# A change to a kernel

A Trainium2 kernel in raw Bass. Each change is traced through the code before it is run; then its result is given, and at the end why.

## The inputs

From the reference program:

~~~python
D_MODEL = 2048
BATCH = 1
SEQ = 256
DEPTH = 2
W_CONV = D_MODEL // 2
HEAD_DIM = 64
N_Q_HEADS = (D_MODEL // 2) // HEAD_DIM
N_KV_HEADS = N_Q_HEADS // 4
GQA_GROUP = N_Q_HEADS // N_KV_HEADS
W_ATT = N_Q_HEADS * HEAD_DIM
W_KV = N_KV_HEADS * HEAD_DIM
W_MIX = W_CONV + W_ATT
IN_SPLITS = [W_CONV, W_CONV, W_CONV, W_ATT, W_KV, W_KV, W_ATT]
W_IN = sum(IN_SPLITS)
CONV_WIDTH = 31
CONV_PAD = CONV_WIDTH // 2
WINDOW = 128
BLK = 128
NUM_BUCKETS = 32
MAX_DISTANCE = 128
PLE_DIM = 256
EPS = 1e-6
NEG = -1e30
N_MIXERS = 2
BLOCK = 128
NEG_INF = -1e30
RMS_EPS = 1e-6
FOX_HEAD_DIM = 64
FOX_HEADS = D_MODEL // FOX_HEAD_DIM
FOX_WIDTH = FOX_HEADS * FOX_HEAD_DIM
FOX_IN = 4 * FOX_WIDTH + FOX_HEADS
SWA_HEAD_DIM = 64
SWA_Q_HEADS = D_MODEL // SWA_HEAD_DIM
SWA_KV_HEADS = SWA_Q_HEADS // 8
SWA_GROUP = SWA_Q_HEADS // SWA_KV_HEADS
SWA_WINDOW = 128
SWA_WIDTH = SWA_Q_HEADS * SWA_HEAD_DIM
SWA_KV_WIDTH = SWA_KV_HEADS * SWA_HEAD_DIM
ROPE_THETA = 500000.0
def setup_inputs(seed=0):
    out = dict(first_inputs(seed))
    for name, value in second_inputs(seed + 1).items():
        if name != "x":
            out[name + "_2"] = value
    return out
def setup_inputs(seed=0):
    import zlib
    import numpy as np
    out = dict(_drawn_inputs(seed))
    spreads = {}
    factors = {'norm_g': 5.873,
     'conv_b': 4.519,
     'cln_g': 7.49,
     'cln_b': 8.0,
     'sink': 8.0,
     'pe_g': 4.456,
     'norm_g_2': 6.484,
     'swa_sinks_2': 35.066,
     'final_g_2': 7.501}
    for name, (base, spread) in spreads.items():
        noise = np.random.default_rng([zlib.crc32(name.encode()), seed]).standard_normal(out[name].shape)
        drawn = base * np.exp(spread * noise) if base else spread * noise
        out[name] = __import__('jax').numpy.asarray(drawn.astype(out[name].dtype))
    for name, factor in factors.items():
        out[name] = (out[name] * factor).astype(out[name].dtype)
    return out
~~~

## The kernel

This version passes the check below. Parts that the changes do not touch are left out, as marked.

~~~python
from contextlib import ExitStack, contextmanager
import numpy as np
import concourse.bass as bass
from concourse import mybir
F32 = mybir.dt.float32
F32R = mybir.dt.float32r
ALU = mybir.AluOpType
ACT = mybir.ActivationFunctionType
AX = mybir.AxisListType
P = 128
S = 256
D = 2048
KT = D // P
NB = S // P
CH = 512
CT = CH // P
RING = 4
PK = 2
PIECES = KT // PK
AHEAD = 3
HD = 64
GH = CH // HD
# ... lines 23 to 27 left out
TAPS = 31
PAD = TAPS // 2
SP_ = S + 2 * PAD
NDVE = CC
# ... lines 32 to 37 stand in the diff
C_VAL, C_GLU, C_Z, C_Q, C_KV, C_GATE = 0, 2, 4, 6, 8, 9
PER = {
    "fox": dict(
        act_step=8, att_done=8, bias_in=48, dve_step=16, gate_act=1, gemm_done=32, gemm_free=4,
        masked=1, maxed=1, mb_free=1, normed=8, o_ready=2, ob_free=1, operand_ready=1, ot_done=2,
        ot_used=1, pool_step=1, pt_done=8, s_free=8, scored=8, t_free=8, w_rounded=32, w_split=32,
        w_used=32, weights_ready=8, y_rounded=1),
    "swa": dict(
        act_step=9, att_done=8, dve_step=20, gate_act=1, gemm_done=16, gemm_free=2, keys_in=48,
# ... lines 47 to 52 left out
class Tally:
# ... lines 54 to 58 left out
    def inc(self, name, by=1):
        self.n[name] = self.n.get(name, 0) + by
        self.latest = name
        return self.sems[name], by
    def dma(self, name):
        self.n[name] = self.n.get(name, 0) + 16
        return self.sems[name], 16
    def again(self, name, back=0):
        v = self.n.get(name, 0) - back
        if v < 1:
            raise ValueError(f"a wait for {v} {name}")
        for reg, per in self.loops:
            if per.get(name):
                v = reg * per[name] + v
        return self.sems[name], v
    def see(self, name, by=1):
        self.skip(name, by)
        return self.again(name)
    def own(self):
        return self.again(self.latest)
    def skip(self, name, by=1):
        self.n[name] = self.n.get(name, 0) + by
    @contextmanager
    def loop(self, eng, name, turns):
        before = dict(self.n)
# ... lines 84 to 99 left out
def two_blocks(nc, x, p, norm_g, w_in, conv_w, conv_b, cln_g, cln_b, sink, rel_bias, w_out, w_pe, pe_g,
               w_pg, final_g, norm_g_2, fox_w_in_2, fox_b_f_2, fox_w_out_2, swa_w_in_2, swa_sinks_2,
               swa_w_out_2, final_g_2, ident_c, tri_c, onehot_c, band_c, masks_c, rope_c, rot_c, out):
    depth = w_in.shape[0]
    per_layer = 11 + 4 + 4 + 4
    with ExitStack() as ctx:
        def sb(name, shape, dt=F32):
            return ctx.enter_context(nc.sbuf_tensor(name, [P] + shape, dt))
        def bank(name, n=1):
# ... lines 109 to 122 left out
        gate = sb("gate", [CT, S])
# ... lines 124 to 131 left out
        ones = sb("ones", [P])
# ... lines 133 to 162 left out
        vec_rows = cacc[:, 0, 0:P]
        cvec_rows = cacc[0:3 * depth * CC, 1, 0:P]
        conv_rows = cacc[0:depth * TAPS, 2:6, :].rearrange("p a b -> p (a b)")
        G = [bank("g0", 2)[:, :], bank("g1", 2)[:, :]]
        AA = bank("att", 4)
        SB, TB, OB, MB = (AA[:, i * CH:(i + 1) * CH] for i in range(4))
        ACC = {0: G[0], 1: G[1], "S": AA[:, 0:2 * CH], "O": AA[:, 2 * CH:4 * CH]}
        def x_bank(g, n):
            return ((G[1][:, (n // 2) * CH:(n // 2 + 1) * CH], (SB, TB)[n // 2])[g % 2])[:, (n % 2) * S:(n % 2 + 1) * S]
        rel_d = nc.dram_tensor("rel_scratch", [16, REL], F32, kind="Internal").ap()
        ck_d = nc.dram_tensor("ck_scratch", [FH, S], F32, kind="Internal").ap()
# ... lines 174 to 180 stand in the diff
            keys_ready keys_swapped q_swapped turned_zero keys_out keys_in sig_ready
            f_done f_used lf_step lf_turned lf_by_token lf_ln cum_done cum_used ck_ready ck_out roped rope_used q_ready
            out_scaled out_done rows_turned rows_copied row_new row_sq row_half row_done gain_in q_roped ones_set vec_turned vec_done lf_done
            x_rounded y_rounded p_rounded masked ln_centred conv_gated keys_roped waited""".split()
# ... lines 185 to 201 left out
        HP = PIECES // 2
# ... lines 203 to 207 left out
        def _(sp):
            t = Tally(sems, PER)
            piece = [0]
            def load(src):
# ... lines 212 to 217 left out
                dst = stage[:, slot, 0:int(np.prod(src.shape[1:]))]
                dst = dst.rearrange("p (k n) -> p k n", k=src.shape[1])
                if len(src.shape) == 4:
                    for i in range(2):
                        sp.dma_start(dst[:, :, i * S:(i + 1) * S], src[:, :, i, :]).then_inc(*t.dma(f"w_loaded{slot}"))
                else:
                    sp.dma_start(dst, src).then_inc(*t.dma(f"w_loaded{slot}"))
            def chunk(w, col, order=INORDER, before=None):
                for n, i in enumerate(order):
                    if before and n in before:
                        before[n]()
                    load(w(PK * i, PK * i + PK, col))
# ... lines 230 to 240 stand in the diff
            def consts():
                L = lambda ap: ap.rearrange("l (k p) -> (l k) p", p=P)
                one = lambda ap: ap.rearrange("(k p) -> k p", p=P)
                at = depth * KT
                for src in (L(pe_g), one(final_g), L(norm_g_2), one(final_g_2)):
                    fetch(vec_rows[at:at + src.shape[0], :], src)
                    at += src.shape[0]
                for i, src in enumerate((conv_b, cln_g, cln_b)):
                    n = depth * CC
# ... lines 250 to 258 left out
            for l in range(depth):
                def bias(g):
                    sp_src = bass.AP(tensor=rel_d.tensor, offset=rel_d.offset + g * GH * REL,
                                     ap=[[1, P], [REL, GH], [1, CM]])
                    sp.dma_start(cm[:, :, :], sp_src).then_inc(*t.dma("bias_in"))
                def bias0():
                    sp.wait_ge(*t.again("rel_out"))
# ... lines 266 to 271 left out
                    sp.sem_inc(sems["waited"], 1)
                    bias(1)
                wi = lambda a, b, c: win[:, l, a:b, c * CH:(c + 1) * CH]
                vg = win[:, l, :, 0:2 * WC].rearrange("p k (h n c) -> p k h n c", h=2, c=S)
# ... lines 276 to 282 stand in the diff
                        before = {4: bias1}
                    if n < 4:
                        chunk(lambda a, b, n: vg[:, a:b, :, n, :], n, before=before)
                    else:
                        chunk(wi, c, before=before)
                t.skip("maxed")
                for c in range(4):
                    load(wpe[:, l, :, c * CH:(c + 1) * CH])
# ... lines 291 to 298 left out
            def fox_bias(g):
# ... lines 300 to 303 left out
                src = ck_d.rearrange("(g c) s -> g c s", c=GH)[g]
                for i, b in enumerate((0, 0, 1)):
                    sp.dma_start(cm[:, :, i * P:(i + 1) * P], row_to_partitions(src[:, b * P:(b + 1) * P], P)).then_inc(*t.dma("bias_in"))
# ... lines 307 to 329 left out
            def swa_keys(g):
# ... lines 331 to 334 left out
                for i in range(2):
                    sp.dma_start(kk[i * HD:(i + 1) * HD, 0, 0:S], k_d[g]).then_inc(*t.dma("keys_in"))
                sp.dma_start(v[:, :, 0:HD], v_d.rearrange("(b p) (g e) -> p g b e", p=P, e=HD)[:, g]).then_inc(*t.dma("keys_in"))
# ... lines 338 to 346 left out
            def gain_rows():
                sp.wait_ge(*t.again("w_used", 9))
                sp.sem_inc(sems["waited"], 1)
                sp.dma_start(row_gain, row_to_partitions(final_g_2, P)).then_inc(*t.dma("gain_in"))
# ... lines 351 to 355 left out
            for b in range(NB):
                for at, end in ((0, CH), (CH, 3 * CH)):
                    sp.wait_ge(*t.see("out_scaled"))
                    sp.sem_inc(sems["waited"], 1)
                    sp.dma_start(out[0, b * P:(b + 1) * P, at:end], ROW[b][:, at:end]).then_inc(*t.dma("out_done"))
# ... lines 361 to 376 left out
        def _(pe):
            t = Tally(sems, PER)
            piece = [0]
            def gemm_piece(kind, acc, xh, xl, i, order, first, last, slots, halves=False):
# ... lines 381 to 383 left out
                for n in range(PK):
# ... lines 385 to 397 left out
                    if kind in ("N", "KV"):
                        width = CH if kind == "N" else S
                        for b in range(NB):
                            for m, (w, xx) in enumerate(terms):
                                at = b * CH if kind == "N" else CH + b * S
# ... lines 403 to 422 left out
            def chunk(kind, x_, parity, work=None, ready=False, order=INORDER, pieces=PIECES, begin=True, end=True, back=1, halves=False):
                xh, xl = x_
                if begin:
# ... lines 426 to 429 left out
                    if parity == "O":
                        pe.wait_ge(*t.again("ob_free"))
                        pe.wait_ge(*t.again(misc_reader[0]))
# ... lines 433 to 439 stand in the diff
            XY = ((a_hi, a_lo), (b_hi, b_lo))
            misc_reader = ["vec_done"]
            def taken():
                pe.wait_ge(*t.again("gemm_free", 1))
            def stats(sums=1):
# ... lines 445 to 493 left out
            def turn(kind, i):
                def go():
                    pe.wait_ge(*t.again("t_free"))
                    pe.wait_ge(*t.see("normed", 2))
                    for j in (2 * i, 2 * i + 1):
                        for n, (kb, qb) in enumerate(tiles(kind)):
                            c, _ = score_cols(kind, qb)
# ... lines 501 to 505 left out
            def attend(kind, values):
                def go():
# ... lines 508 to 512 left out
                    for i in range(GH // 2):
                        dst, at = (OB, MB)[i // 2], (i % 2) * S
                        for kb in range(NB):
                            n = [x[0] for x in pairs].index(kb)
                            first = pairs[n][1]
                            for j in (2 * i, 2 * i + 1):
                                mm = pe.matmul(dst[half(j):half(j) + HD, at + first * P:at + S], values(j, kb),
# ... lines 520 to 523 left out
                    t.skip("mb_free")
                    misc_reader[0] = "mb_free"
                return go
            def heads(kind, values, at=0, extra=()):
# ... lines 528 to 546 stand in the diff
                pe.transpose(MB[:, 0:n], vec_rows[0:n, :], ident[0:n, :][:, 0:n]).then_inc(*t.inc("gains_turned"))
                t.skip("gains_done")
            def turn_consts():
                pe.wait_ge(*t.see("consts_in", 16 * CONSTS))
                pe.wait_ge(*t.again("gains_done"))
                pe.wait_ge(*t.again("h_new"))
                pe.transpose(MB[:, 0:P], vec_rows, ident[:, :])
                n = cvec_rows.shape[0]
                pe.transpose(MB[:, P:P + n], cvec_rows, ident[0:n, :][:, 0:n])
                n = depth * TAPS
                for c in range(CC):
                    mm = pe.transpose(OB[:, c * n:(c + 1) * n], conv_rows[:, c * P:(c + 1) * P], ident[0:n, :][:, 0:n])
                mm.then_inc(*t.inc("vec_turned"))
# ... lines 560 to 570 stand in the diff
                def turn_p():
                    pe.wait_ge(*t.see("p_in", 16))
                    pe.wait_ge(*t.again(misc_reader[0]))
                    misc_reader[0] = "p_split"
# ... lines 575 to 603 left out
                    return lambda j: keys(j)[:, g * S:(g + 1) * S]
                def values1(g):
                    return lambda j, kb: v[:, kb, (2 * g + j // 4) * HD:(2 * g + j // 4 + 1) * HD]
                def keys_there():
# ... lines 608 to 614 stand in the diff
                chunk("KV", A, p0)
                chunk("T", A, p1)
                chunk("T", A, p0, work=score_slots("full", keys1(0), (4, 10), keys_there))
                chunk("T", A, p1, work=heads("full", values1(0), 6))
                chunk("T", A, p0, work=score_slots("full", keys1(1), (3, 6, 9, 12), taken))
                chunk("T", A, p1, work=heads("full", values1(1), 6))
                chunk("T", A, p0)
# ... lines 622 to 624 left out
                for c in range(4):
                    chunk("T", B, (p1, p0)[c % 2], ready=c == 0, order=ATT_HALF, pieces=HP, back=1 if c else 3,
                          work={1: {3: [ln_sum(0)]}, 2: {2: [ln_sum(1)], 6: [ln_spread]}}.get(c))
                for c in range(4):
                    chunk("T", B, (p1, p0)[c % 2], ready=c == 0, order=CONV_HALF, pieces=HP,
                          work={1: [stats()], 6: [spread_rs()]} if c == 2 else None)
# ... lines 631 to 633 left out
            A, B = XY if depth % 2 == 0 else XY[::-1]
# ... lines 635 to 646 left out
            def turn_lf():
                pe.wait_ge(*t.see("consts2_in", 16 * 5))
# ... lines 649 to 708 left out
            work = heads("causal", swa_values, 7)
# ... lines 710 to 721 left out
        def _(dve):
            t = Tally(sems, PER)
            def split():
                if not t.loops and t.n["w_split"] >= RING + TOTAL:
                    return
                slot = t.n["w_split"] % RING
                dve.wait_ge(*t.see("w_rounded"))
                dve.tensor_tensor(w_lo[:, slot, :], stage[:, slot, :], w_hi[:, slot, :].bitcast(F32), ALU.subtract).then_inc(*t.inc("w_split"))
            def chunk(hooks=None, pieces=PIECES):
                for i in range(pieces):
                    split()
                    for step in (hooks or {}).get(i, ()):
                        step()
            def evac(parity, how, pieces=PIECES):
                def go():
                    dve.wait_ge(*t.see("gemm_done", pieces))
                    dve.wait_ge(*t.again("gemm_free"))
                    how(g4(parity))
                return go
            def scaled(dst, k=1.0):
                def how(g):
                    dve.wait_ge(*t.own())
                    dve.scalar_tensor_tensor(out=dst, in0=g, scalar=k, in1=spread(rs[:, 0:S], 0, CT),
                                                op0=ALU.mult, op1=ALU.mult).then_inc(*t.inc("gemm_free"))
                return how
            def keys_values():
                def how(g):
                    dve.wait_ge(*t.own())
                    dve.tensor_tensor(kk[:, 0, :].rearrange("p (j s) -> p j s", j=2), g[:, 0:2, :],
                                         spread(rs[:, 0:S], 0, 2), ALU.mult).then_inc(*t.inc("dve_step"))
                    for b in range(NB):
                        dve.tensor_scalar(v[:, b, 0:S], g[:, 2 + b, :], rs[:, S + b:S + b + 1], None, ALU.mult).then_inc(*t.inc("gemm_free" if b else "dve_step"))
                return how
            def var():
                def go():
                    dve.wait_ge(*t.see("stat_done"))
                    dve.wait_ge(*t.own())
                    dve.tensor_scalar(rs[:, S:], MB[:, 0:NB], 1.0 / D, EPS, ALU.mult, ALU.add).then_inc(*t.inc("var_ready"))
# ... lines 760 to 770 left out
                    dve.tensor_tensor(s_[:, 0:2, :], s_[:, 0:2, :], s_[:, 2:4, :], ALU.add).then_inc(*t.inc("dve_step"))
# ... lines 772 to 775 left out
                        dve.tensor_tensor(s_[:, 0, :], s_[:, 0, :], s_[:, 1, :], ALU.add).then_inc(*t.inc("dve_step"))
# ... lines 777 to 779 left out
            def low(dst, g, gain):
                def go():
                    for k in range(4 * g, 4 * g + 4):
                        dve.wait_ge(*t.see("x_rounded"))
                        dve.scalar_tensor_tensor(out=dst[1][:, k, :], in0=h[:, k, :], scalar=gain(k),
                                                 in1=dst[0][:, k, :].bitcast(F32), op0=ALU.mult,
                                                 op1=ALU.subtract).then_inc(*t.inc("operand_ready" if k % 4 == 3 else "dve_step"))
# ... lines 787 to 806 left out
            def with_sink(sink_ap):
                def go():
                    dve.wait_ge(*t.own())
                    s8 = spread(sink_ap, 1, NB)
                    dve.tensor_tensor(top[:, :, :], mx[:, :, :], s8, ALU.max).then_inc(*t.inc("dve_step"))
                    dve.wait_ge(*t.own())
                    dve.tensor_scalar(nbias[:, :, :], top[:, :, :], -1.0, None, ALU.mult).then_inc(*t.inc("dve_step"))
                    dve.tensor_tensor(es[:, :, :], s8, top[:, :, :], ALU.subtract).then_inc(*t.inc("maxed"))
# ... lines 815 to 822 left out
                        dve.tensor_tensor(d, d, es[:, 4 * lot:4 * lot + 4, :], ALU.add).then_inc(*t.inc("dve_step"))
# ... lines 824 to 833 left out
            def gated():
                dve.wait_ge(*t.see("gate_act"))
                dve.wait_ge(*t.own())
                for lot, src in enumerate((OB, MB)):
                    dve.wait_ge(*t.again("att_done", 4 * (1 - lot)))
                    dve.tensor_tensor(gate[:, 2 * lot:2 * lot + 2, :], gate[:, 2 * lot:2 * lot + 2, :],
                                         src[:, :].rearrange("p (j s) -> p j s", j=2), ALU.mult).then_inc(*t.inc("mb_free" if lot else "ob_free"))
            def low_of(src, dst_hi, dst_lo):
                def go():
                    dve.wait_ge(*t.see("y_rounded"))
                    dve.tensor_tensor(dst_lo, src, dst_hi.bitcast(F32), ALU.subtract).then_inc(*t.inc("operand_ready"))
                return go
            def x_new(g):
                def go():
                    if g % 2 == 0:
                        dve.tensor_copy(h[:, 4 * g:4 * g + 4, :], g4(1)).then_inc(*t.inc("h_new"))
                    else:
                        for n, src in enumerate((SB, TB)):
                            k = 4 * g + 2 * n
                            dve.tensor_copy(h[:, k:k + 2, :], src[:, :].rearrange("p (j s) -> p j s", j=2)).then_inc(
                                *t.inc("h_new" if n else "dve_step"))
                return go
            def consts():
                dve.wait_ge(*t.see("vec_turned"))
                dve.tensor_copy(gains[:, depth:, :], MB[:, depth * KT:P].rearrange("p (a k) -> p a k", k=KT)).then_inc(*t.inc("dve_step"))
                dve.tensor_copy(cvec[:, :, :, :], MB[:, P:P + 3 * depth * CC].rearrange("p (a l c) -> p a l c", a=3, l=depth)).then_inc(*t.inc("dve_step"))
                dve.tensor_copy(cw[:, :, :, :], OB[:, 0:CC * depth * TAPS].rearrange("p (c l k) -> p c l k", c=CC, l=depth)).then_inc(*t.inc("vec_done"))
                dve.wait_ge(*t.see("rel_ready"))
                dve.wait_ge(*t.see("consts_in", 16 * CONSTS))
                dve.tensor_tensor(relt, SB[0:16, :], band, ALU.add).then_inc(*t.inc("rel_bias_done"))
                dve.wait_ge(*t.own())
                dve.tensor_tensor(both_gains[:, :], gains[:, 4, :], gains[:, 5, :], ALU.mult).then_inc(*t.inc("dve_step"))
                t.skip("glu_zeroed")
# ... lines 867 to 892 stand in the diff
            for l in range(depth):
                (a_hi_, a_lo_), (b_hi_, b_lo_) = (XY, XY[::-1])[l % 2]
                p0, p1 = l % 2, 1 - l % 2
                def val_glu(n):
                    def how(g):
                        dve.wait_ge(*t.own())
                        for d, src, event in ((glu[:, 2 * n:2 * n + 2, PAD:PAD + S], g[:, 0:2, :], "dve_step"),
                                              (gate[:, 2 * (n % 2):2 * (n % 2) + 2, :], g[:, 2:4, :], "gemm_free")):
                            dve.scalar_tensor_tensor(out=d, in0=src, scalar=1.0, in1=spread(rs[:, 0:S], 0, 2),
                                                     op0=ALU.mult, op1=ALU.mult).then_inc(*t.inc(event))
                    return how
                def glu_mul(n):
                    def go():
                        dve.wait_ge(*t.see("gate_act"))
                        dve.wait_ge(*t.own())
                        d = glu[:, 2 * n:2 * n + 2, PAD:PAD + S]
                        dve.tensor_tensor(d, d, gate[:, 2 * (n % 2):2 * (n % 2) + 2, :], ALU.mult).then_inc(*t.inc("glu_done"))
                        dve.wait_ge(*t.own())
                    return go
# ... lines 912 to 920 left out
                def taps(first, n):
                    def go():
                        for m in range(first, first + n):
# ... lines 924 to 926 left out
                            src = glu[:, c, k:k + S]
# ... lines 928 to 938 left out
                def conv_chunk(hooks, counts, pieces=PIECES, ahead=None, after=None):
# ... lines 940 to 948 left out
                def p_low():
                    dve.wait_ge(*t.see("p_rounded"))
                    dve.tensor_tensor(pe_lo[:, :, :], MB[:, :].rearrange("p (k s) -> p k s", k=2),
                                         pe_hi[:, :, :].bitcast(F32), ALU.subtract).then_inc(*t.inc("p_split"))
                if l:
                    tail.setdefault(7, []).append(var())
                chunk(tail)
                at = 2 if l else 3
                conv_chunk({at: [lambda: dve.wait_ge(*t.again("glu_zeroed")), take_rs, evac(p0, val_glu(0))], at + 1: [glu_mul(0)]}
# ... lines 958 to 965 stand in the diff
                    def bias_there():
                        dve.wait_ge(*t.see("bias_in", 16))
                    hooks = {}
                    for j in range(GH):
                        hooks.setdefault((1, 2, 4, 5)[j // 2], []).append(biased("full", j, bias_there, 1 if g else 2))
                    hooks[6] = [with_sink(sinks[:, l * 16 + g * GH:l * 16 + (g + 1) * GH])]
                    return hooks
                def normed_heads():
# ... lines 974 to 985 stand in the diff
                t.skip("gemm_free", 4)
                def centre(s):
                    if s == 0:
# ... lines 989 to 997 left out
                        dve.tensor_tensor(sq[:, 0:n, :], sq[:, 0:n, :], sq[:, n:2 * n, :], ALU.add).then_inc(*t.inc("dve_step"))
                        dve.wait_ge(*t.own())
                    dve.tensor_tensor(mean[:, :], sq[:, 0, :], sq[:, 1, :], ALU.add).then_inc(*t.inc("ln_sum"))
                def ln_var():
                    dve.wait_ge(*t.see("ln_bc"))
                    dve.wait_ge(*t.own())
                    dve.tensor_scalar(rs2[:, S:], SB[:, S:S + NB], 1.0 / WC, EPS, ALU.mult, ALU.add).then_inc(*t.inc("ln_used"))
                def ln_scale(s):
# ... lines 1006 to 1009 left out
                    dve.tensor_tensor(d, d, spread(SB[:, 0:S], 0, 4), ALU.mult).then_inc(*t.inc("ln_scaled"))
# ... lines 1011 to 1020 left out
                def add_h(parity, g):
# ... lines 1022 to 1025 left out
                    return evac(parity, how, HP)
                def h_low(g):
                    return low_of(h[:, 4 * g:4 * g + 4, :], a_hi_[:, 4 * g:4 * g + 4, :], a_lo_[:, 4 * g:4 * g + 4, :])
                def e_gain(g):
                    def go():
                        dve.wait_ge(*t.own())
                        for k in range(4 * g, 4 * g + 4):
# ... lines 1033 to 1039 stand in the diff
                chunk({0: halves(conv_gate)[1:] + [add_h(p1, 2)], 1: halves(conv_low)[:1], 2: halves(conv_low)[1:]}, HP)
                chunk({0: [add_h(p0, 3)], 1: [add_squares(0)], 2: [add_squares(1)]}, HP)
                chunk({0: [add_h(p1, 0)], 1: [h_low(0)], 2: [add_squares(2)], 3: [add_squares(3)]}, HP)
                chunk({0: [add_h(p0, 1)], 1: [h_low(1)], 2: [var()]}, HP)
                chunk({0: [take_rs, add_h(p1, 2)], 1: [h_low(2)], 2: [e_gain(0)], 3: [e_gain(1)]}, HP)
                def add_e(g):
                    def go():
                        t.skip("gemm_done", PIECES)
                        dve.wait_ge(*t.see("gemm_free"))
                        dve.wait_ge(*t.own())
                        dve.tensor_tensor(gate[:, :, :], gate[:, :, :], ue[:, 4 * g:4 * g + 4, :], ALU.mult).then_inc(*t.inc("dve_step"))
                        dve.wait_ge(*t.own())
                        d = h[:, 4 * g:4 * g + 4, :]
                        dve.tensor_tensor(d, d, gate[:, :, :], ALU.add).then_inc(*t.inc("h_new"))
# ... lines 1054 to 1060 left out
                tail = {0: [add_e(3)], 2: [low((b_hi_, b_lo_), 3, next_gain)], 3: [add_squares(3, i, sums) for i in range(sums)]}
            A, B = XY if depth % 2 == 0 else XY[::-1]
            def gained(g):
                def go():
                    for k in range(4 * g, 4 * g + 4):
                        dve.scalar_tensor_tensor(out=h[:, k, :], in0=h[:, k, :], scalar=gains[:, 4, k:k + 1], in1=rs2[:, 0:S],
                                                 op0=ALU.mult, op1=ALU.mult).then_inc(*t.inc("dve_step"))
# ... lines 1068 to 1071 left out
                dve.tensor_scalar(rs2[:, S:], MB[:, 0:NB], 1.0 / D, EPS, ALU.mult, ALU.add).then_inc(*t.inc("dve_step"))
                dve.tensor_scalar(rs[:, S:], MB[:, NB:2 * NB], 1.0 / D, None, ALU.mult).then_inc(*t.inc("dve_step"))
# ... lines 1074 to 1076 left out
                dve.tensor_tensor(rs[:, S:], rs[:, S:], mx[:, 0, :], ALU.mult).then_inc(*t.inc("dve_step"))
# ... lines 1078 to 1083 left out
                dve.tensor_copy(rs2[:, 0:S], MB[:, S:2 * S]).then_inc(*t.inc("dve_step"))
# ... lines 1085 to 1089 left out
            def forget():
                dve.wait_ge(*t.see("gemm_done"))
                dve.wait_ge(*t.own())
                dve.tensor_tensor(lf_rows, OB[0:FH, 0:S], rs[0:FH, 0:S], ALU.mult).then_inc(*t.inc("dve_step"))
                dve.wait_ge(*t.see("consts2_in", 16 * 5))
                dve.wait_ge(*t.own())
                dve.tensor_scalar(lf_rows, lf_rows, bf, None, ALU.add).then_inc(*t.inc("dve_step"))
# ... lines 1097 to 1099 left out
                dve.tensor_scalar(lf_rows, lf_rows, 0.0, None, ALU.min).then_inc(*t.inc("dve_step"))
            def log_f():
                dve.wait_ge(*t.see("lf_ln"))
                dve.wait_ge(*t.own())
                dve.tensor_tensor(lf_rows, lf_rows, lf_scratch, ALU.subtract).then_inc(*t.inc("lf_done"))
            def lf_by_token():
                dve.wait_ge(*t.see("lf_turned"))
                dve.tensor_copy(ck[:, :, 1, :], OB[:, S:S + NB * FH].rearrange("p (b h) -> p b h", b=NB)).then_inc(*t.inc("lf_by_token"))
            def sums_out():
                dve.wait_ge(*t.see("cum_done"))
                dve.tensor_copy(ck[:, :, 0, :], OB[:, 0:NB * FH].rearrange("p (b h) -> p b h", b=NB)).then_inc(*t.inc("dve_step"))
                dve.tensor_scalar(nck, OB[0:FH, S:2 * S], -1.0, None, ALU.mult).then_inc(*t.inc("cum_used"))
            chunk({0: [take_rs2, forget, evac(0, scaled(q[:, :, :], QSCALE)), log_f], 2: [gained(0)], 3: [lf_by_token],
                   4: [gained(1)], 5: [sums_out], 6: [gained(2)], 7: [gained(3)]})
            def fox_attention(g):
# ... lines 1115 to 1119 left out
                def fox_max():
                    dve.wait_ge(*t.own())
                    cq = ck[:, :, 0, part(g, GH)].rearrange("p b h -> p h b")
                    dve.tensor_tensor(top[:, :, :], mx[:, :, :], cq, ALU.add).then_inc(*t.inc("dve_step"))
                    dve.wait_ge(*t.own())
                    dve.tensor_tensor(nbias[:, :, :], cq, top[:, :, :], ALU.subtract).then_inc(*t.inc("maxed"))
# ... lines 1126 to 1159 left out
                dve.tensor_tensor(x_, x_, spread(rope[:, 0, :], 0, 2), ALU.mult).then_inc(*t.inc("dve_step"))
# ... lines 1161 to 1164 left out
                    dve.tensor_scalar(rope[base:base + 8, 1, :], rope[base:base + 8, 1, :], -1.0, None, ALU.mult).then_inc(*t.inc("dve_step"))
# ... lines 1166 to 1168 left out
                dve.tensor_tensor(turned[:, :, :], turned[:, :, :], spread(rope[:, 1, :], 0, CT), ALU.mult).then_inc(*t.inc("dve_step"))
                dve.tensor_tensor(q[:, :, :], q[:, :, :], spread(rope[:, 0, :], 0, CT), ALU.mult).then_inc(*t.inc("dve_step"))
# ... lines 1171 to 1192 left out
            def row_add(parity, c, blocks=range(NB), pieces=PIECES, event="gemm_done"):
                def go():
                    for b in blocks:
                        if b == blocks[0]:
                            dve.wait_ge(*t.see(event, pieces))
                        d = ROW[b][:, c * CH:(c + 1) * CH]
                        dve.tensor_tensor(d, d, G[parity][:, b * CH:(b + 1) * CH], ALU.add).then_inc(*t.inc("gemm_free" if b else "row_new"))
                return go
            def row_times(c, blocks=range(NB), event="dve_step"):
                def go():
                    for b in blocks:
                        d = ROW[b][:, c * CH:(c + 1) * CH]
                        dve.tensor_tensor(d, d, row_gain[:, c * CH:(c + 1) * CH], ALU.mult).then_inc(*t.inc(event))
# ... lines 1206 to 1212 left out
                    dve.tensor_tensor(mx[:, 0, :], den[:, 1, :] if i == 0 else mx[:, 0, :], den[:, i, :], ALU.add).then_inc(*t.inc("dve_step"))
                    dve.wait_ge(*t.own())
                dve.tensor_scalar(mx[:, 0, :], mx[:, 0, :], 1.0 / D, EPS, ALU.mult, ALU.add).then_inc(*t.inc("dve_step"))
# ... lines 1216 to 1238 left out
        def _(act):
            t = Tally(sems, PER)
            def fetch(dst, src, name):
                act.dma_start(dst, src).then_inc(*t.dma(name))
            def rounded():
# ... lines 1244 to 1251 left out
                act.copy(w_hi[:, slot, :], stage[:, slot, :]).then_inc(*t.inc("w_rounded"))
            def chunk(hooks=None, pieces=PIECES):
                for i in range(pieces):
                    rounded()
                    for step in (hooks or {}).get(i, ()):
                        step()
# ... lines 1258 to 1260 left out
                def go():
                    for k in range(4 * g, 4 * g + 4):
                        f_(dst[0][:, k, :], h[:, k, :], ACT.Copy, "x_rounded", scale=gain(k))
                return go
            def square(g, src, first=True):
                def go():
                    act.wait_ge(*t.again("ssq_done", 1))
                    f_((gate, turned)[g % 2][:, :, :], src[:, 4 * g:4 * g + 4, :], ACT.Square, "sq_done")
                    t.skip("ssq_done")
                return go
            def two_squares(g):
                def go():
                    for i in range(2):
                        act.wait_ge(*t.again("ssq_done", 1))
                        for n in range(4):
                            k = 4 * g + n
                            f_((gate, turned)[i][:, n, :], h[:, k, :], ACT.Square, "sq_done" if n == 3 else "act_step",
                               scale=gains[:, 4, k:k + 1] if i else 1.0)
                        t.skip("ssq_done")
# ... lines 1280 to 1282 left out
            XY = ((a_hi, a_lo), (b_hi, b_lo))
# ... lines 1284 to 1297 left out
            def copy_turned(kind, heads_):
                n = (4 if kind == "full" else 3) * P
                def go():
                    for j in heads_:
                        act.wait_ge(*t.see("pt_done"))
                        act.copy(uw[:, j, 0:n], (TB, SB)[j % 2][:, 0:n]).then_inc(*t.inc("t_free"))
                return go
            def gate_silu(chunks):
                def go():
                    act.wait_ge(*t.see("gemm_free", chunks))
                    f_(gate[:, :, :], gate[:, :, :], ACT.Silu, "gate_act")
                return go
            def high_of(src, dst, event, n=1):
                def go():
# ... lines 1312 to 1341 stand in the diff
                p0, p1 = l % 2, 1 - l % 2
                act.wait_ge(*t.again("p_turned") if l else t.again("ones_set"))
                fetch(p_in[:, :, :], p[l, 0].rearrange("(b s) d -> s b d", s=P), "p_in")
                def glu_sig(n):
                    def go():
                        act.wait_ge(*t.see("gemm_free"))
                        d = gate[:, 2 * (n % 2):2 * (n % 2) + 2, :]
                        f_(d, d, ACT.Sigmoid, "gate_act")
                    return go
                def p_high():
                    act.wait_ge(*t.see("p_turned"))
                    act.copy(pe_hi[:, :, :], MB[:, :].rearrange("p (k s) -> p k s", k=2)).then_inc(*t.inc("p_rounded"))
# ... lines 1354 to 1358 left out
                    def go():
                        act.wait_ge(*t.see("gemm_free"))
                        f_(z[s], z[s], ACT.Silu, "az_act")
                    return go
                def ln_squares(s):
                    def go():
                        act.wait_ge(*t.see("ln_centred"))
                        f_(glu[:, 4 * s:4 * s + 4, PAD:PAD + S], cacc[:, 4 * s:4 * s + 4, :], ACT.Square, "ln_sq")
                    return go
                def conv_silu(s):
                    def go():
                        act.wait_ge(*t.see("ln_scaled"))
                        for c in range(4 * s, 4 * s + 4):
                            f_(cacc[:, c, :], cacc[:, c, :], ACT.Silu, "conv_act" if c % 4 == 3 else "act_step",
                               scale=cvec[:, 1, l, c:c + 1], bias=cvec[:, 2, l, c:c + 1])
                    return go
                def take_e(c):
                    def go():
                        act.wait_ge(*t.see("gemm_done"))
                        act.wait_ge(*t.again("gemm_free"))
                        act.copy(ue[:, 4 * c:4 * c + 4, :], g4((p1, "S", "O", p0)[c])).then_inc(*t.inc("gemm_free"))
# ... lines 1380 to 1405 left out
                def gate_sig(c):
                    src = g4((p1, p0)[c % 2])
                    def go():
                        act.wait_ge(*t.see("gemm_done", PIECES))
                        act.wait_ge(*t.again("gemm_free"))
                        act.wait_ge(*t.again("ssq_done"))
                        act.wait_ge(*t.own())
                        f_(gate[:, :, :], src, ACT.Sigmoid, "gemm_free")
# ... lines 1414 to 1422 left out
                for g in range(3):
                    chunk({0: [gate_sig(g)], 2: [h_wait, squares(g)], 4: [high(B, g, next_gain)]})
                tail = {0: [gate_sig(3)], 1: [h_wait, high(B, 3, next_gain)], 2: [squares(3)]}
            A, B = XY if depth % 2 == 0 else XY[::-1]
# ... lines 1427 to 1469 left out
            def copy_rows(g):
                def go():
                    act.wait_ge(*t.see("rows_turned"))
                    for b, src in enumerate((SB, TB)):
                        act.copy(ROW[b][:, g * CH:(g + 1) * CH], src[:, :]).then_inc(*t.inc("rows_copied" if b else "act_step"))
# ... lines 1475 to 1496 left out
                def go():
                    for b in range(NB):
                        act.wait_ge(*t.see("gemm_free" if b else "row_new"))
                        act.wait_ge(*t.own())
                        f_(turned[:, 2 * b:2 * b + 2, :].rearrange("p a s -> p (a s)"), ROW[b][:, c * CH:(c + 1) * CH],
                           ACT.Square, "row_sq", accum_out=den[:, c, b:b + 1])
# ... lines 1503 to 1508 left out
            for b in range(NB):
# ... lines 1510 to 1512 left out
                act.activation(d, d, ACT.Copy, scale=rs[:, S + b:S + b + 1]).then_inc(*t.inc("act_step"))
                act.wait_ge(*t.own())
                act.dma_start(out[0, b * P:(b + 1) * P, 3 * CH:], d).then_inc(*t.dma("out_done"))
        @block.gpsimd
        def _(pool):
            t = Tally(sems, PER)
            w = P // len(PRIMED)
            for i, (name, n) in enumerate(PRIMED.items()):
                end = P if name == "ones_set" else (i + 1) * w
                pool.memset(ones[:, i * w:end], 1.0).then_inc(sems[name], n)
            pool.memset(minus_half[:, :], -0.5).then_inc(*t.inc("pool_step"))
            pool.wait_ge(*t.own())
            def inverse_root(x_, diagonal, event, name):
                pool.wait_ge(*t.see(event))
                pool.tensor_tensor(x_, x_, spread(minus_half[:, 0], 0, NB), ALU.pow).then_inc(*t.inc("pool_step"))
# ... lines 1528 to 1535 left out
            for x_ in (rs2[:, S:], rs[:, S:]):
                pool.tensor_tensor(x_, x_, spread(minus_half[:, 0], 0, NB), ALU.pow).then_inc(*t.inc("pool_step"))
            pool.wait_ge(*t.own())
            pool.tensor_tensor(rs[:, S:], rs[:, S:], rs2[:, S:], ALU.mult).then_inc(*t.inc("pool_step"))
            pool.tensor_tensor(diag2[:, :, :], spread(ident[:, :], 0, NB), spread(rs2[:, S:], 1, P), ALU.mult).then_inc(*t.inc("pool_step"))
# ... lines 1541 to 1599 left out
~~~

## The check

Each version is built for the chip and then run in the instruction-level simulator with its race detector on. The run must end, and the outputs must be finite and agree with the reference within bounds. A version can fail by a data race, a semaphore race, a deadlock, NaN or inf, wrong values, a read of memory that it has not written, or a refusal by the build. The simulator fills memory that was never written with NaN and refuses most reads of bytes that still belong to an earlier tile.

## Change 1, to the kernel above

~~~diff
--- before.py
+++ after.py
@@ -32,6 +32,7 @@
 CONSTS = 14
 REL = 512
 APART = 240
+WARM = 9
 REL0 = S - 1
 CM = 3 * P
 FH = 32
@@ -174,7 +175,7 @@
         k_d = nc.dram_tensor("k_scratch", [4, HD, S], F32, kind="Internal").ap()
         v_d = nc.dram_tensor("v_scratch", [S, 4 * HD], F32, kind="Internal").ap()
         names = """w_rounded w_split w_used gemm_free operand_ready
-            dve_step act_step pool_step x_in0 x_in1 x_in2 x_in3 gains_in gains_turned gains_done x_turned consts_in consts2_in tables_in rel_ready rel_out rel_bias_done
+            dve_step act_step pool_step x_in0 x_in0b x_in1 x_in2 x_in3 x_kept gains_in gains_turned gains_done x_turned consts_in consts2_in tables_in rel_ready rel_out rel_bias_done
             bias_in scored s_free maxed weights_ready pt_done t_free att_done normed ob_free mb_free
             gate_act glu_zeroed ident_in glu_done conv_act ln_sum ln_bc ln_used ln_sq ln_var ln_pow ln_scaled az_act
             sq_done ssq_done stat_done var_ready rs_ready rs_spread rs_taken ln_spread p_in p_turned p_split h_new e_ready
@@ -230,11 +231,11 @@
             t.skip("rel_out", 16)
             t.skip("ck_out", 16)
             t.skip("att_done", (depth * 2 + 4) * GH)
-            def x_part(g):
-                def go():
-                    cols = slice(g * CH, (g + 1) * CH)
+            def x_part(event, at, n):
+                def go():
+                    cols = slice(at, at + n)
                     sp.dma_start(u[:, :].rearrange("p (b d) -> p b d", b=NB)[:, :, cols],
-                                 x[0].rearrange("(b p) d -> p b d", p=P)[:, :, cols]).then_inc(*t.dma(f"x_in{g}"))
+                                 x[0].rearrange("(b p) d -> p b d", p=P)[:, :, cols]).then_inc(*t.dma(event))
                 return go
             def fetch(dst, src):
                 sp.dma_start(dst, src).then_inc(*t.dma("consts_in"))
@@ -276,7 +277,9 @@
                 for n, c in enumerate(ORDER):
                     before = None
                     if l == 0 and n == 0:
-                        before = {g: x_part(g) for g in range(4)} | {4: consts}
+                        x_part("x_in0", 0, S)()
+                        before = {g: x_part(f"x_in{g}", g * CH, CH) for g in range(1, 4)} | {4: consts}
+                        before[1] = lambda: (x_part("x_in0b", S, S)(), x_part("x_in1", CH, CH)())
                     if n == 4:
                         before = {0: bias0}
                     if n == 7:
@@ -433,7 +436,7 @@
                     t.skip("gemm_free")
                 work = work or {}
                 for n, i in enumerate(order[:pieces]):
-                    if ready and n % 2 == 0:
+                    if ready == "each" or ready and n % 2 == 0:
                         pe.wait_ge(*t.see("operand_ready"))
                     gemm_piece(kind, ACC[parity], xh, xl, n, i, begin and n == 0, end and n == pieces - 1,
                                [work.get(2 * n, ()), work.get(2 * n + 1, ())], halves and n == pieces - 1)
@@ -528,19 +531,23 @@
                 work = {at + 2 * i: [turn(kind, i)] for i in range(GH // 2)}
                 work[at + GH] = [*extra, attend(kind, values)]
                 return work
-            def turn_x(g):
-                def go():
-                    pe.wait_ge(*t.see(f"x_in{g}", 16))
+            def turn_x(g, tiles_=range(4), event=None):
+                def go():
+                    pe.wait_ge(*t.see(event or f"x_in{g}", 16))
                     if g >= 2:
-                        pe.wait_ge(*t.again("h_new", 1))
-                    for n in range(4):
+                        pe.wait_ge(*t.again("x_kept", 3 - g))
+                        t.skip("h_new")
+                    for n in tiles_:
                         dst = x_bank(g, n)
                         for b in range(NB):
                             k = 4 * g + n
                             mm = pe.transpose(dst[:, b * P:(b + 1) * P], u[:, b * D + k * P:b * D + (k + 1) * P], ident[:, :])
                     mm.then_inc(*t.inc("x_turned"))
-                    t.skip("h_new")
-                return go
+                return go
+            def warm_up():
+                pe.wait_ge(*t.again("ones_set"))
+                for _ in range(WARM):
+                    pe.matmul(OB[:, 0:P], ones[:, :], ones[:, :], start=True, stop=True)
             def turn_gains():
                 pe.wait_ge(*t.see("gains_in", 16))
                 n = depth * KT
@@ -560,11 +567,13 @@
                 t.skip("vec_done")
                 pe.matmul(SB[0:16, :], relb, onehot, start=True, stop=True).then_inc(*t.inc("rel_ready"))
                 t.skip("rel_bias_done")
+            warm_up()
             pe.wait_ge(*t.see("ident_in", 16))
             turn_gains()
-            turn_x(0)()
+            turn_x(0, (0, 1))()
+            turn_x(0, (2, 3), "x_in0b")()
             turn_x(1)()
-            pe.wait_ge(*t.again("ones_set"))
+            t.skip("x_kept", 2)
             for l in range(depth):
                 A, B = (XY, XY[::-1])[l % 2]
                 flip = l % 2
@@ -608,7 +617,7 @@
                     taken()
                     pe.wait_ge(*t.see("keys_swapped", 32))
                 p0, p1 = flip, 1 - flip
-                chunk("T", A, p0, ready=True, work={15: [stats()]} if l else {3: [turn_x(2)], 5: [turn_x(3)], 11: [turn_consts]})
+                chunk("T", A, p0, ready=True if l else "each", work={15: [stats()]} if l else {3: [turn_x(2)], 5: [turn_x(3)], 11: [turn_consts]})
                 chunk("T", A, p1, work={3: [spread_rs()]} if l else {2: [stats()], 6: [spread_rs()]})
                 chunk("T", A, p0)
                 chunk("T", A, p1, work={2: [turn_p]})
@@ -867,26 +876,25 @@
             def gain_of(n):
                 return lambda k: both_gains[:, k:k + 1] if n == 4 else gains[:, n, k:k + 1]
             XY = ((a_hi, a_lo), (b_hi, b_lo))
-            def x_low(g):
+            def x_low(g, tiles_=range(4)):
                 def go():
                     dve.wait_ge(*t.see("x_turned"))
-                    for n in range(4):
+                    for n in tiles_:
                         k = 4 * g + n
                         if n % 2 == 0:
                             dve.wait_ge(*t.see("x_rounded", 2))
                         dve.scalar_tensor_tensor(out=XY[0][1][:, k, :], in0=x_bank(g, n), scalar=gains[:, 0, k:k + 1],
                                                  in1=XY[0][0][:, k, :].bitcast(F32), op0=ALU.mult,
-                                                 op1=ALU.subtract).then_inc(*t.inc("operand_ready" if n == 3 else "dve_step"))
+                                                 op1=ALU.subtract).then_inc(*t.inc("operand_ready" if n % 2 else "dve_step"))
                 return go
             dve.wait_ge(*t.see("gains_turned"))
             dve.tensor_copy(gains[:, 0:depth, :], MB[:, 0:depth * KT].rearrange("p (a k) -> p a k", k=KT)).then_inc(*t.inc("gains_done"))
             dve.wait_ge(*t.again("gains_done"))
             split()
-            x_low(0)()
+            x_low(0, (0, 1))()
+            x_low(0, (2, 3))()
+            split()
             x_low(1)()
-            split()
-            x_new(0)()
-            x_new(1)()
             split()
             tail = {1: [x_low(2), x_new(2)], 2: [x_low(3), x_new(3)],
                     4: [add_squares(0)], 5: [consts, add_squares(1)], 6: [add_squares(2), add_squares(3)]}
@@ -958,8 +966,8 @@
                            | ({} if l else {1: [var()]}), (0, 0, 0, 3, 4, 4, 4, 4) if l else (0, 0, 0, 0, 4, 5, 5, 5))
                 STEADY = (2, 4, 3, 4, 4, 4, 4, 3)
                 conv_chunk({0: [evac(p1, val_glu(1))], 2: [glu_mul(1)]}, STEADY)
-                conv_chunk({0: [evac(p0, val_glu(2))], 2: [glu_mul(2)], 4: [p_low]}, STEADY)
-                conv_chunk({0: [evac(p1, val_glu(3))], 2: [glu_mul(3)]}, STEADY)
+                conv_chunk({0: [evac(p0, val_glu(2))], 2: [glu_mul(2)], 4: [p_low]}, (2, 3, 3, 3, 3, 4, 4, 3))
+                conv_chunk({0: [evac(p1, val_glu(3))], 2: [glu_mul(3)]}, (2, 3, 3, 3, 3, 3, 3, 3))
                 def q_in(parity):
                     return evac(parity, scaled(q[:, :, :], QSCALE))
                 def attention(g):
@@ -974,12 +982,12 @@
                     return {0: [norms("full", 0)], 1: [norms("full", 1)]}
                 def low_att(g):
                     return low_of(gate[:, :, :], b_hi_[:, 8 + 4 * g:12 + 4 * g, :], b_lo_[:, 8 + 4 * g:12 + 4 * g, :])
-                conv_chunk({0: [evac(p0, keys_values())]}, (2, 3, 3, 4, 4, 3, 3, 3), ahead={7: [q_in(p1)]})
+                conv_chunk({0: [evac(p0, keys_values())]}, (2, 2, 3, 3, 3, 3, 3, 3), ahead={7: [q_in(p1)]})
                 conv_chunk(attention(0), (2, 0, 0, 3, 0, 0, 3, 3), ahead={7: [q_in(p0)]})
-                conv_chunk(normed_heads(), (0, 0, 4, 4, 4, 4, 4, 2))
-                conv_chunk({0: [evac(p1, scaled(gate[:, :, :]))]} | attention(1), (0, 0, 0, 4, 0, 0, 3, 4),
+                conv_chunk(normed_heads(), (0, 0, 4, 4, 5, 5, 4, 3))
+                conv_chunk({0: [evac(p1, scaled(gate[:, :, :]))]} | attention(1), (0, 0, 0, 5, 0, 0, 4, 4),
                            after={1: [gated], 2: [low_att(0)]})
-                conv_chunk({0: [evac(p0, scaled(gate[:, :, :]))] + normed_heads()[0], 1: normed_heads()[1]}, (0, 0, 4, 4, 4, 4, 4, 2))
+                conv_chunk({0: [evac(p0, scaled(gate[:, :, :]))] + normed_heads()[0], 1: normed_heads()[1]}, (0, 0, 4, 4, 5, 5, 4, 3))
                 conv_chunk({0: [gated, low_att(1), evac(p1, scaled(z[0]))]}, (1, 3, 4, 4, 4, 4, 4, 4), ahead={7: [evac(p0, scaled(z[1]))]})
                 conv_chunk({}, (2, 3, 3, 3), 4)
                 t.skip("gemm_done", 4)
@@ -1033,7 +1041,7 @@
                             dve.scalar_tensor_tensor(out=ue[:, k, :], in0=ue[:, k, :], scalar=gains[:, 2 + l, k:k + 1],
                                                         in1=rs[:, 0:S], op0=ALU.mult, op1=ALU.mult).then_inc(*t.inc("dve_step"))
                     return go
-                conv_chunk({}, (4, 4, 4, 4), HP)
+                conv_chunk({}, (5, 5, 4, 4), HP)
                 assert spent[0] == CC * TAPS, spent
                 chunk({0: [add_h(p1, 0)], 1: halves(centre), 2: [ln_total]}, HP)
                 chunk({0: [ln_var, add_h(p0, 1)], 2: halves(ln_scale), 3: halves(conv_gate)[:1]}, HP)
@@ -1312,30 +1320,40 @@
                     act.wait_ge(*t.see(event, n))
                     act.copy(dst, src).then_inc(*t.inc("y_rounded"))
                 return go
+            fetch(vec_rows[0:depth * KT, :], norm_g.rearrange("l (k p) -> (l k) p", p=P), "gains_in")
             fetch(ident[:, :], ident_c, "ident_in")
-            fetch(vec_rows[0:depth * KT, :], norm_g.rearrange("l (k p) -> (l k) p", p=P), "gains_in")
             def h_wait():
                 act.wait_ge(*t.see("h_new"))
             act.wait_ge(*t.again("ones_set"))
             f_(es[:, 0, 0:1], ones[:, 0:1], ACT.Copy)
-            def x_high(g):
+            def x_high(g, tiles_=range(4)):
                 def go():
                     act.wait_ge(*t.see("x_turned"))
-                    for n in range(4):
+                    for n in tiles_:
                         k = 4 * g + n
                         f_(XY[0][0][:, k, :], x_bank(g, n), ACT.Copy, "x_rounded", scale=gains[:, 0, k:k + 1])
                 return go
+            def x_keep(g):
+                for n in (0, 2):
+                    dst = h[:, 4 * g + n:4 * g + n + 2, :].rearrange("p k s -> p (k s)")
+                    src = (G[1][:, n // 2 * CH:(n // 2 + 1) * CH], (SB, TB)[n // 2][:, :])[g]
+                    act.copy(dst, src).then_inc(*t.inc("x_kept" if n else "act_step"))
             rounded()
             act.wait_ge(*t.see("gains_done"))
-            x_high(0)()
+            x_high(0, (0, 1))()
+            x_high(0, (2, 3))()
+            rounded()
             x_high(1)()
             rounded()
-            rounded()
+            x_keep(0)
+            x_keep(1)
+            def x_there():
+                act.wait_ge(*t.again("x_kept"))
             def rel_table():
                 act.wait_ge(*t.see("rel_bias_done"))
                 fetch(rel_d, relt, "rel_out")
-            tail = {1: [x_high(2)], 2: [x_high(3)], 3: [h_wait, square(0, h)],
-                    4: [h_wait, square(1, h)], 5: [h_wait, square(2, h)], 6: [h_wait, square(3, h)], 7: [rel_table]}
+            tail = {1: [x_high(2)], 2: [x_high(3)], 3: [x_there, square(0, h)],
+                    4: [square(1, h)], 5: [h_wait, square(2, h)], 6: [h_wait, square(3, h)], 7: [rel_table]}
             for l in range(depth):
                 B = XY[1 - l % 2]
                 A = XY[l % 2]
~~~

### Trace

1. The hunks in order.
- `WARM = 9` is added.
- New semaphores `x_in0b` and `x_kept`.
- SP: `x_part(event, at, n)` loads `u` columns `at:at+n`.
- SP: `x_in0` covers columns 0:256 before the chunk; `x_in0b` (256:512) and `x_in1` come before piece 1.
- PE `chunk`: `ready == "each"` waits on `operand_ready` at every piece.
- PE `turn_x`: tile subsets; for g ≥ 2 it waits on `x_kept` instead of `h_new`. `warm_up` writes `OB[:, 0:P]` from `ones`.
- PE prologue: `warm_up()`, a split `turn_x(0)`, `t.skip("x_kept", 2)`.
- First PE chunk of layer 0 uses "each".
- DVE `x_low`: subsets, `operand_ready` on odd n. `x_new(0)`, `x_new(1)` are removed.
- Five DVE tap schedules and the last `conv_chunk` tuple change.
- ACT: two fetches swap; `x_high` takes subsets; new `x_keep` copies `G[1]`, `SB`, `TB` into `h`; the tail waits change.

2. Do the loads still cover x? `x_in0` is 0:256, `x_in0b` 256:512, `x_in1..3` 512:2048. `turn_x(0, (0, 1))` reads k = 0, 1, columns 0:256, after `x_in0` ≥ 16; `turn_x(0, (2, 3), "x_in0b")` reads 256:512 after its own semaphore. Each DMA has a semaphore to itself, so every wait is met by one transfer only.

3. Tap count. Old sums: 28, 28, 25, 11, 22, 11, 22, 16 = 163. New sums: 25, 23, 23, 11, 25, 13, 25, 18 = 163. The assertion `spent[0] == CC * TAPS` keeps holding. The running total now lags earlier (25 vs 28, 48 vs 56), so no tap runs ahead of its `glu_mul`; the final taps still end in the same chunk.

4. Counts.
- `x_turned`: PE increments 1, 2 (g0 halves), 3 (g1), 4, 5. ACT and DVE each see five times in that order.
- `x_rounded`: ACT gives 16; DVE sees 2 at each even n, 8 times.
- `operand_ready`: DVE gives one per odd n, 8 in all; PE sees 8 pieces, piece n needing k = 2n, 2n+1.
- `h_new`: DVE now gives 2 (`x_new(2)`, `x_new(3)`); PE skips 2, so `turn_consts` waits for 2; ACT `h_wait` sees 1, 2.
- `x_kept`: ACT gives 1, 2; PE waits `again("x_kept", 1)` = 1 for g2 and 2 for g3.
All sides agree.

5. Is there a cycle? PE `turn_x(2)` sits in slot 3, after piece 1, needing `operand_ready` 2 and `x_kept` 1. ACT reaches `x_keep(0)` after three `rounded()` calls, as many as before, and `x_high(1)` needs only `x_turned` 3 from the PE prologue. DVE's second `split()` precedes `x_low(1)` and ACT's second `rounded()` precedes `x_high(1)`, so the order matches. The body of `rounded` is left out. No cycle appears in the printed lines.

6. `warm_up`: `ones` is read after `ones_set`, the wait that moved up from later in the prologue. fp32 operands `[128,128]`, output 128 columns in `OB`, `start=True` each time. The next writer of `OB` is PE itself in `turn_consts`; the Trainium skill's "PSUM — Partial Sum Buffer" states that matmuls start and complete in program order. No other engine touches `OB` then. Closed.

7. Banks of the turned x. `G[1]` is two banks: tiles 0, 1 in bank A, tiles 2, 3 in bank B for even g; `SB`, `TB` for odd g. PE's second `turn_x(0)` writes bank B while ACT reads bank A: different banks. `x_high(0, (0, 1))` reads both tiles of bank A, increments `x_rounded` to 2, and DVE waits for 2 before reading bank A. Likewise 4 for bank B, 6 for `SB`, 8 for `TB`. These reader pairs are ordered.

8. `x_keep` is a second ACT read of the same banks, previously done by DVE after its own `x_low`. Does anything keep it apart from DVE's `x_low` reads? ACT order: `x_high(1)` (x_rounded 5..8), `rounded()`, `x_keep(0)` (banks A, B), `x_keep(1)` (`SB`, `TB`). DVE order: `x_low(0, ...)`, `split()`, `x_low(1)` (reads `SB` after x_rounded 6, `TB` after 8). `x_keep` has no wait of its own. The third `rounded()` may hold a wait in the lines left out; a ring wait for slot 2 of `RING = 4` concerns `w_loaded`, `w_split` or `w_used`, and ACT does not name `operand_ready` in any printed line. DVE's `x_low(1)` on `TB` starts once `x_rounded` reaches 8, and ACT's `x_keep(1)` on `SB`, `TB` follows three instructions later with no edge from DVE. The Trainium skill's "PSUM — Partial Sum Buffer" states that ScalarE and VectorE reads of one bank and quadrant together raise a collision. These reads are unordered; whether the detector flags a read against a read is uncertain.

9. The removed `x_new(0)`, `x_new(1)` carried an ordering: PE's wait on `h_new` came from DVE after `x_low`, guarding the overwrite of the banks against DVE's reads. Does `turn_x(2)` still follow DVE's reads of `G[1]`? It runs in slot 3 of piece 1, after PE saw `operand_ready` 2, incremented by `x_low(0)` n = 3, the last DVE read of bank B; 1 came from n = 1. The n = 0 and n = 2 instructions increment only `dve_step`, but the DVE queue is strict FIFO and they precede on the same engine. ACT's reads are closed by `x_kept` 1, incremented by the last copy of `x_keep(0)`.

10. `turn_x(3)` overwrites `SB` and `TB` in slot 5 = 2·2+1, inside piece n = 2. PE has then seen `operand_ready` 3 only. Value 3 comes from `x_low(1)` n = 1 (k = 5, `SB`). Value 4 comes from n = 3 (k = 7, `TB`), and PE waits for it only at piece 3, after `turn_x(3)`. In the old code `ready=True` at n = 2 waited for 2, which then meant all of `x_low(1)`, and `h_new` covered it too. Now the only extra wait is `x_kept` 2, from ACT. Does ACT's `x_keep(1)` follow DVE's reads of `TB`? By step 8 no printed wait says so: a `w_split` wait in the third `rounded()` could at most name DVE's second `split()`, which precedes `x_low(1)`, and the third `split()` itself waits for that `rounded()`. So PE's transposes into `TB` (n = 2, 3, tiles 14, 15) are unordered with DVE's reads `in0=x_bank(1, 2)` and `x_bank(1, 3)`. This is a write against a read on the same PSUM bytes with no semaphore chain.

11. Remaining places. `square(0, h)` waits `x_kept` 2, covering both copies into `h[0:8]`, so `square(1, h)` is covered too. DVE's later reads of `h[0:8]` follow `sq_done`-type chains through ACT. `x_low(2)` and `x_new(2)` read `G[1]` after `x_turned` 4; `x_new(2)` follows `x_low(2)`, which waited for `x_rounded` 12. The swapped fetches have separate semaphores. No space grows beyond two semaphores.

12. Weighing. The build and counts hold, and no deadlock was found. Step 10 gives a missing edge on every schedule: `turn_x(3)` writes `TB` having seen `operand_ready` 3 and `x_kept` 2, neither ordered after DVE's reads of `TB`. Step 8 gives an earlier unordered ACT/DVE pair on shared banks, a bank conflict of the same class. The forecast is a data race on PSUM.

Verdict before the run: it fails with a data race (chance of passing: 10 in 100).

### Result

The version failed with a data race.

~~~text
PsumBankConflict: PSUM bank conflict (core 0): Activation READ(g1) and the earlier DVE READ(g1) both use PSUM bank 2, partitions 0-31, and nothing orders them: the earlier instruction is DVE instruction #4 and engine Activation is only synchronized with DVE instructions through #1.
Prior Instruction I-14711 : DVE TensorScalarPtr out=[dt.float32r@a_lo_set+256:[[4096, 128], [1, 256]]] in=[dt.float32@g1_set+256:[[1024, 128], [1, 256]], dt.float32@gains_set+1:[[128, 128], [1, 1]], dt.float32@a_hi_set+256:[[4096, 128], [1, 256]]] op0=AluOpType.mult reverse0=False op1=AluOpType.subtract reverse1=False apply_transpose=False is_tensor_scalar_addr=False is_scalar_tensor_tensor=True is_tensor_tensor_scan=False negate_second_output=False  update:S[operand_ready]++1
Current Instruction I-18360 : ACT TensorCopy out=[dt.float32@h_set:[[4096, 128], [1, 512]]] in=[dt.float32@g1_set:[[1024, 128], [1, 512]]]  update:S[act_step]++1
~~~

## Trying a fix

Step 8: Activation I-18360 is `x_keep(0)`'s first copy, and DVE #4, I-14711, is `x_low(0, (0, 1))` on tile 1, in bank 2. A wait on `operand_ready` before each copy orders both readers and, through `x_kept` 2, also closes step 10's overwrite of `TB`.

~~~diff
--- before.py
+++ after.py
@@ -1338,4 +1338,5 @@
                     dst = h[:, 4 * g + n:4 * g + n + 2, :].rearrange("p k s -> p (k s)")
                     src = (G[1][:, n // 2 * CH:(n // 2 + 1) * CH], (SB, TB)[n // 2][:, :])[g]
+                    act.wait_ge(*t.see("operand_ready"))
                     act.copy(dst, src).then_inc(*t.inc("x_kept" if n else "act_step"))
             rounded()
~~~

The four copies wait for `operand_ready` 1 to 4, which DVE raises after its last read of each bank. `x_kept` 1 and 2 then carry both engines' reads to `turn_x(2)` and `turn_x(3)`. DVE reaches 4 with two splits and `x_rounded` 8, all issued by Activation earlier, so no cycle appears. The remaining risk is a hidden fault in the new tap schedules or in lines left out, such as another use of `operand_ready` on Activation. Chance of passing: 86 in 100.

The patched version passed the check.

The pass confirms that the ordered copies satisfy the detector; the patched version was not run on a chip. The patch cures the fault, since all four copies need DVE's reads of their bank finished. It gives up only the overlap of those copies with `x_low`, and it keeps the whole change. No run tested the new tap schedules alone or showed step 10's pair to be a fault.

## Why change 1 failed

Two engines may not touch one bank and quadrant together, reads against reads included: the rule is in the message and in the Trainium skill's "PSUM — Partial Sum Buffer". On the chip colliding readers get an error status and mostly wrong data. Before the change DVE made these copies itself in `x_new(0)` and `x_new(1)`, after `x_low` on the same queue.

The trace in hindsight. Step 8 decided it. It dwelt on `SB` and `TB`, while the reported pair is the earlier one on the first `G[1]` bank. The result settles its doubt: a read against a read is flagged. Step 12 led with step 10's pair, which the run never reported, though it called step 8's conflict earlier.

That second fault is not shown. DVE's third `split()` follows `x_low(1)`, and PE must wait for that split before it reads `w_lo` in piece 2. If that wait, in the left-out lines of `gemm_piece`, comes before slot 5, `turn_x(3)` is ordered after DVE's reads of `TB`. Step 10 looked for `w_split` only in ACT's `rounded()`, so its "no semaphore chain" and step 12's "missing edge on every schedule" are unsupported. In the patched version `x_kept` 2 follows `operand_ready` 4, so the order holds there either way.

Two counts in the trace are false. Step 1 counts five changed tap schedules besides the last tuple, but the diff changes six. Step 3 sums `(2, 2, 3, 3, 3, 3, 3, 3)` to 23, but it is 22, so the new total is 162 against 163. The equal totals therefore cannot be why the assertion holds, although it did hold, since this version was built and run. Steps 5, 8 and 10 rested on the left-out body of `rounded`, and step 11 on left-out `add_squares`.

To carry over. When a PSUM read moves from one engine to another, check that its read is ordered, before or after, against every other engine's access to the same bank and quadrant, reads included. Check also that later writers waiting on the moved read's semaphore still follow the old engine's reads.
